# A change to a kernel

A Trainium2 kernel in raw Bass. Each change is traced through the code before it is run; then its result is given, and at the end why.

## The inputs

From the reference program:

~~~python
D_MODEL = 2048
BATCH = 1
SEQ = 256
DEPTH = 1
CHUNK = 64
N_MIXERS = 4
CONV_KERNEL = 31
LN_EPS = 1e-5
RWKV_HEAD_DIM = 64
RWKV_HEADS = D_MODEL // RWKV_HEAD_DIM
DECAY_LORA = 96
AAA_LORA = 96
GATE_LORA = 256
GN_EPS = 64e-5
SHORT_KERNEL = 3
FOX_HEAD_DIM = 128
FOX_HEADS = D_MODEL // FOX_HEAD_DIM
Q_BLOCK = 128
D_FF = 4 * D_MODEL
RMS_EPS = 1e-6
HEAD_DIM = 128
N_GDN_HEADS = 8
N_MOBA_HEADS = 8
GDN_WIDTH = N_GDN_HEADS * HEAD_DIM
MOBA_WIDTH = N_MOBA_HEADS * HEAD_DIM
MIX_WIDTH = GDN_WIDTH + MOBA_WIDTH
IN_PROJ_WIDTH = 4 * GDN_WIDTH + 2 * N_GDN_HEADS + 3 * MOBA_WIDTH
GDN_CONV = 4
GDN_CHUNK = 64
MOBA_BLOCK = 256
MOBA_TOPK = 3
MOBA_Q_CHUNK = 64
REL_BUCKETS = 32
REL_MAX_DIST = 128
MEM_LEN = 256
N_XATTN_HEADS = 4
XATTN_WIDTH = N_XATTN_HEADS * HEAD_DIM
D_FF_2 = 5632
FFN_CONV = 3
EPS = 1e-6
NEG = -1e30
_drawn_inputs = setup_inputs
def setup_inputs(seed=0):
    out = dict(first_inputs(seed))
    for name, value in second_inputs(seed + 1).items():
        if name != "x":
            out[name + "_2"] = value
    return out
def setup_inputs(seed=0):
    import zlib
    import numpy as np
    out = dict(_drawn_inputs(seed))
    spreads = {}
    factors = {'norm1_g': 3.925,
     'norm2_g': 2.963,
     'cc_b_in': 3.185,
     'cc_ln_g': 3.297,
     'cc_ln_b': 3.362,
     'mix_norm_g_2': 3.254,
     'gdn_norm_g_2': 8.0,
     'moba_norm_g_2': 4.376,
     'xattn_norm_g_2': 8.0,
     'mem_norm_g_2': 8.0,
     'ffn_norm_g_2': 12.363,
     'ffn_conv_b_2': 18.167,
     'final_norm_g_2': 7.895}
    for name, (base, spread) in spreads.items():
        noise = np.random.default_rng([zlib.crc32(name.encode()), seed]).standard_normal(out[name].shape)
        drawn = base * np.exp(spread * noise) if base else spread * noise
        out[name] = __import__('jax').numpy.asarray(drawn.astype(out[name].dtype))
    for name, factor in factors.items():
        out[name] = (out[name] * factor).astype(out[name].dtype)
    return out
~~~

## The kernel

This version passes the check below. Parts that the changes do not touch are left out, as marked.

~~~python
from contextlib import ExitStack
import numpy as np
import concourse.bass as bass
from concourse import mybir
F32 = mybir.dt.float32
F32R = mybir.dt.float32r
ALU = mybir.AluOpType
ACT = mybir.ActivationFunctionType
AX = mybir.AxisListType
P = 128
T = 256
TT = T // P
D = 2048
KT = D // P
COLS = 512
CT = COLS // P
PAIR = COLS // 2
PT = PAIR // P
SLOT_K = 2
DFF = 8192
MLP_CHUNK = 1024
DFF2 = 5632
CONV_K = 31
GDN_K = 4
FFN_K = 3
HD = 128
NG = 8
NM = 8
NX = 4
CHUNK = 64
NCH = T // CHUNK
GW = NG * HD
NEG = -1e30
RAW = 4
SPLIT = 4
BUCKETS = 32
TURN_AFTER = 7
N_MLP = DFF // MLP_CHUNK
N_FFN = DFF2 // COLS
def rel_buckets(distance):
    max_exact = BUCKETS // 2
    nf = np.maximum(distance, 1).astype(np.float32)
    large = max_exact + (np.log(nf / np.float32(max_exact)) / np.float32(np.log(128 / max_exact))
# ... lines 44 to 50 stand in the diff
    i, j = np.arange(P)[:, None], np.arange(P)[None, :]
# ... lines 52 to 57 stand in the diff
    }
    out = {k: v.astype(np.float32) for k, v in out.items()}
    out["causal_neg"] = np.where(same & (i >= j), 0, NEG).astype(np.float32)
    i, j = i[:BLOCK], j[:, :BLOCK]
    blocks = [i == j]
    for n in range(1, 6):
        m = ((i >> n) == (j >> n)) & (((i >> (n - 1)) & 1) == 1) & (((j >> (n - 1)) & 1) == 0)
        blocks += [m, m.T] if n == 1 else [m.T]
    blocks = np.concatenate(blocks + [np.zeros((BLOCK, BLOCK), bool)], axis=1).astype(np.float32)
    for n in range(2):
        out[f"blocks_{n + 1}"] = np.tile(blocks[:, n * P:(n + 1) * P], (P // BLOCK, 1))
    return np.stack([out[k] for k in MASKS], axis=1)
def bucket_rows():
    distance = 255 - np.arange(BIAS_W)
    hot = (rel_buckets(np.maximum(distance, 0))[None, :] == np.arange(BUCKETS)[:, None]).astype(np.float32)
    neg = np.where(distance >= 0, 0, NEG).astype(np.float32)
    return hot, np.broadcast_to(neg, (NM, BIAS_W)).copy()
VECTORS = [("norm1_g", 16), ("norm2_g", 16), ("cc_b_in", 32), ("cc_dw_b", 16), ("cc_ln_g", 16),
           ("cc_ln_b", 16), ("cc_b_out", 16), ("final_g", 16), ("mix_norm_g_2", 16), ("gdn_norm_g_2", 1),
           ("moba_norm_g_2", 1), ("xattn_norm_g_2", 16), ("mem_norm_g_2", 16), ("ffn_norm_g_2", 16),
           ("ffn_conv_b_2", 44), ("final_norm_g_2", 16)]
FILTERS = [("cc_dw", 16, CONV_K), ("gdn_conv_w_2", 24, GDN_K), ("ffn_conv_w_2", 44, FFN_K)]
def columns():
    at, n = {}, 0
    for name, tiles in VECTORS:
        at[name] = n
        n += tiles
    for name, tiles, taps in FILTERS:
        at[name] = n
        n += tiles * taps
    return at, n
COL, N_COLS = columns()
class Signal:
    def __init__(self, handle, step=1):
        self.handle, self.step, self.count, self.values, self.rehearsing = handle, step, 0, {}, True
    def mark(self, *key):
        self.count += self.step
        if key:
            self.values[key] = self.count
        return self.handle, self.step
    def note(self, *key):
        self.values[key] = self.count
    def at(self, *key):
        if self.rehearsing:
            return self.handle, self.values.get(key, 1)
        return self.handle, self.values[key]
    def last(self):
        return self.handle, self.count
class Ring:
    def __init__(self, buffers):
        self.buffers, self.n, self.holder, self.place, self.given = buffers, 0, {}, {}, {}
    def take(self, *key):
        i = self.n % len(self.buffers)
        self.n += 1
        before = self.holder.get(i)
        self.holder[i], self.place[key] = key, i
        return self.buffers[i], self.given.get(before, [])
    def at(self, *key):
        return self.buffers[self.place.get(key, 0)]
# ... lines 117 to 170 left out
EARLY = KT // SLOT_K * 2
WARM = 5
WIDE_K = SLOT_K * COLS // PAIR
class Kernel:
    def __init__(self, nc, stack, dram):
        self.nc, self.stack, self.dram = nc, stack, dram
        self.signals = []
        self.pe_done, self.act_done, self.dve_done, self.pool_done = (
            self.new_signal(n) for n in ("pe_done", "act_done", "dve_done", "pool_done"))
        self.w_landed = [self.new_signal(f"w_landed{i}", 16) for i in range(RAW)]
        self.x_landed = [self.new_signal(f"x_landed{n}", 16) for n in range(KT // PT)]
        self.mem_landed = [self.new_signal(f"mem_landed{g}", 16) for g in range(CT)]
        self.w_early = [self.new_signal(f"w_early{i}", 16) for i in range(SPLIT)]
        self.landed = {n: self.new_signal(f"{n}_landed", 16) for n in (
            "masks", "columns", "more masks", "filters", "one_hot", "bias_neg", "rel_bias", "w_ba", "heads", "bias")}
        self.bias_stored, self.x_stored = self.new_signal("bias_stored", 16), self.new_signal("x_stored", 16)
        self.buffers()
        self.plan()
        self.rings = [self.acc, self.bank, self.sq, self.tmp, self.gate, self.glu, self.ffn_pad, self.ffn_gate] = [
            Ring(b) for b in (self.acc_buf, self.bank_buf, self.sq_buf, self.tmp_buf, self.gate_buf, self.glu_buf,
                              self.ffn_pad_buf, self.ffn_gate_buf)]
        self.rewind()
    def new_signal(self, name, step=1):
        self.signals.append(Signal(self.stack.enter_context(self.nc.semaphore(name)), step))
        return self.signals[-1]
    def sbuf(self, name, shape, dt=F32, stack=None):
        return (stack or self.stack).enter_context(self.nc.sbuf_tensor(name, shape, dt))[:]
    def psum(self, name, shape):
        return self.stack.enter_context(self.nc.psum_tensor(name, shape, F32))[:]
    def col(self, name, i, n=1):
        return self.cols[:, COL[name] + i:COL[name] + i + n]
    def m(self, name):
        return self.mask[:, MASKS.index(name), :]
    def block_mask(self, name):
        n = BLOCK_MASKS.index(name)
        at = n * BLOCK % P
        return self.m(f"blocks_{n * BLOCK // P + 1}")[:, at:at + BLOCK]
    def buffers(self):
        self.x = self.sbuf("x_residual", [P, KT, T])
        with ExitStack() as early:
            self.normed = self.sbuf("h_plain", [P, KT, T], F32, early)
        self.h = side_by_side(self.sbuf("h_operand", [P, KT, 2, T], F32R))
        self.mem_k = self.sbuf("mem_k", [P, NX, T])
        self.mem_v = self.sbuf("mem_v", [P, TT, NX * HD])
        self.w_raw = [self.sbuf(f"w_raw{i}", [P, SLOT_K, COLS]) for i in range(RAW)]
        with ExitStack() as early:
            self.mem_in = self.sbuf("mem_in", [P, KT, T], F32, early)
        self.w_hi = [self.sbuf(f"w_hi{i}", [P, SLOT_K, COLS], F32R) for i in range(SPLIT)]
        with ExitStack() as early:
            self.w_first = [self.sbuf(f"w_first{i}", [P, SLOT_K, COLS], F32, early) for i in range(SPLIT)]
        self.w_lo = [self.sbuf(f"w_lo{i}", [P, SLOT_K, COLS], F32R) for i in range(SPLIT)]
        self.sq_buf = [self.sbuf("squares", [P, CT, T])]
        self.tmp_buf = [self.sbuf(f"scratch{i}", [P, CT, T]) for i in range(2)]
        self.square_sum = [b.rearrange("p k t -> p (k t)") for b in self.tmp_buf]
        rows = self.sbuf("rows", [P, 2, T])
        self.row = {norm: rows[:, i % 2, :] for i, norm in enumerate(NORMS)}
# ... lines 227 to 233 stand in the diff
            sb = lambda name, shape, dt=F32: self.sbuf(name, shape, dt, first)
            with ExitStack() as early:
                self.mem_scaled, self.squares = (self.sbuf(n, [P, KT, T], F32, early) for n in ("mem_scaled", "first_squares"))
            with ExitStack() as early:
                self.sbuf("below_conv_hi", [P, KT, T], F32R, early)
                conv_hi = self.sbuf("conv_hi", [P, KT, T], F32R, early)
            hidden = sb("mlp_hidden", [P, KT, 2, T], F32R)
            self.u = sb("conv_out", [P, KT, T])
            self.gate_buf = [sb(f"gate{i}", [P, PT, T]) for i in range(2)]
            self.glu_buf = [sb(f"glu{i}", [P, PT, CONV_K - 1 + T]) for i in range(3)]
            self.mean, self.mem_col = sb("mean", [P, T]), sb("mem_column", [P, TT])
            self.conv_operand = Operand(conv_hi, sb("conv_lo", [P, KT, T], F32R))
        first, second = (b.rearrange("p k t -> p (k t)") for b in self.tmp_buf)
        self.hot, self.neg, self.rel = first[0:BUCKETS, 0:BIAS_W], second[0:NM, 0:BIAS_W], second[0:BUCKETS, COLS:COLS + NM]
        self.inputs = [self.sbuf(f"heads{g}", [P, 4, CT, T]) for g in range(2)]
# ... lines 249 to 262 stand in the diff
            self.ba_rows = sb("ba_rows", [2 * NG, T])
            self.w_ba = sb("w_ba", [P, KT * 2 * NG])
            self.w_ba_hi, self.w_ba_lo = (sb(n, [P, KT * 2 * NG + P - 2 * NG], F32R) for n in ("w_ba_hi", "w_ba_lo"))
        self.sbuf("below_mid", [P, below_mid + TT * CT * P])
        self.mid = side_by_side(self.sbuf("mid_operand", [P, KT, 2, T], F32R))
        self.q_t, self.k_t, self.z = ([x[:, n] for x in self.inputs] for n in range(3))
        by_token = lambda x: x.rearrange("p k t -> p (k t)").rearrange("p (t h n) -> p t h n", t=TT, h=CT)
        self.v_beta = self.o = [by_token(x[:, 3]) for x in self.inputs]
        self.z_tok = [by_token(z) for z in self.z]
        self.mq, self.mk = self.q_t, self.k_t
        self.decay, self.a, self.a_t, self.u_t, self.qk_t = ([self.work[:, n, t] for t in range(TT)] for n in range(5))
        flat = lambda n: self.work[:, n].rearrange("p t h n -> p (t h n)")
        by_block = lambda x: x.rearrange("p (s t h n) -> p s t h n", t=TT, h=CT, n=BLOCK)
        self.inv_u = by_block(flat(0)[:, 0:CT * P])
        self.y = by_block(flat(0)[:, CT * P:CT * P + CT * P // 2])
        self.sums_by_row = flat(1)[:, 0:2 * T]
        self.qk_squares = [flat(n).rearrange("p (h t) -> p h t", h=CT) for n in (1, 2)]
        off = self.sq_buf[0].rearrange("p k t -> p (k t)")
        self.a_blocks, self.off = by_block(off[:, 0:CT * P]), by_block(off[:, CT * P:CT * P + CT * P // 2])
        self.kb, self.kd = (by_token(b) for b in self.tmp_buf)
        self.bias_sb = self.work[:, 0:2].rearrange("p a t h n -> p (a t h n)").rearrange("p (h j) -> p h j", h=NM)
        self.moba_e = [flat(2), flat(3), flat(4)]
        self.cross_q = self.inputs[0][:, 0]
        self.cross_e = [x.rearrange("p k t -> p (k t)") for x in (*(self.inputs[1][:, 1 + i] for i in range(3)), self.inputs[0][:, 1])]
        self.cross_small = self.inputs[1][:, 0].rearrange("p k t -> p (k t)")[:, 0:NX * 3 * TT].rearrange(
            "p (h a t) -> p h a t", h=NX, a=3)
        self.cross_col = self.inputs[1][:, 0].rearrange("p k t -> p (k t)")[:, NX * 3 * TT:NX * 3 * TT + TT]
        spare = self.inputs[1].rearrange("p a k t -> p (a k t)")
        wide = FFN_K - 1 + T
        self.ffn_pad_buf = [spare[:, i * CT * wide:(i + 1) * CT * wide].rearrange("p (k t) -> p k t", k=CT) for i in range(2)]
        self.ffn_gate_buf = [self.inputs[0][:, 2 + i] for i in range(2)]
        ct = MLP_CHUNK // P
        self.mlp_mid = [side_by_side(hidden[:, i * ct:(i + 1) * ct]) for i in range(2)]
        self.ffn_mid = [side_by_side(self.mid.both[:, i * CT:(i + 1) * CT]) for i in range(FFN_MID)]
        self.w_raw_wide, self.w_hi_wide, self.w_lo_wide = (
            [w.rearrange("p k n -> p (k n)").rearrange("p (k n) -> p k n", n=PAIR) for w in ws] for ws in (self.w_raw, self.w_hi, self.w_lo))
    def rewind(self):
        for s in self.signals:
            s.count = 0
        for r in self.rings:
            r.n, r.holder = 0, {}
        self.pe_beside, self.act_beside, self.dve_beside, self.pool_beside = (Threads() for _ in range(4))
    def plan(self):
        d = self.dram
        self.parts, self.slots, self.on_pool, self.order = [], {}, [], {}
        def product(key, name, col, pool, k0=0, n=D):
            first = len(self.parts)
            for r in range(k0, k0 + n, SLOT_K * P):
                self.parts.append([d[name][r:r + SLOT_K * P, col:col + COLS].rearrange("(k p) n -> p k n", p=P)])
            self.slots[key] = range(first, len(self.parts))
            self.on_pool += [pool and i % pool == 0 for i in self.slots[key]]
        def wide(key, name, col, k0=0, n=D, in_turn=False):
            steps, rows = [], range(k0, k0 + n, WIDE_K * P)
            for s, half in [(s, half) for s in range(len(rows)) for half in range(2)] if in_turn else [
                    (s, half) for half in range(2) for s in range(len(rows))]:
                steps.append((half, s, len(self.parts)))
                c = col + half * PAIR
                self.parts.append([d[name][rows[s]:rows[s] + WIDE_K * P, c:c + PAIR].rearrange("(k p) n -> p k n", p=P)])
                self.on_pool.append(False)
            self.order[key] = [(half, s, i, s == len(rows) - 1) for half, s, i in steps]
        for b in range(D // PAIR):
            first = len(self.parts)
            for r in range(0, D, SLOT_K * P):
# ... lines 326 to 345 left out
        for b in MOBA_BLOCKS:
            product(("moba", b), "w_in_2", 4 * GW + 2 * NG + b * COLS, 0)
        for g in range(2):
            product(("w_in", 3, g), "w_in_2", 3 * GW + g * COLS, 0)
        for half, b in W_OUT_ORDER:
            product(("w_out", half, b), "w_out_2", b * COLS, 0, half * GW, GW)
        wide(("xq",), "w_xq_2", 0)
        for b, half in XO_ORDER:
# ... lines 354 to 473 left out
    for half, s, i, last in k.order[key]:
# ... lines 475 to 498 left out
    for half, s, i, last in k.order[key]:
# ... lines 500 to 504 left out
    for half, s, i, last in k.order[key]:
# ... lines 506 to 510 left out
    for half, s, i, last in k.order[key]:
# ... lines 512 to 593 left out
def pe_total(k, pe, norm):
# ... lines 595 to 598 left out
    pe.matmul(bank[:, 0:T], k.m("ones"), k.square_sum[0][:, 0:T], start=True, stop=True).then_inc(*k.pe_done.mark("total", norm))
def act_row(k, act, norm, row_free):
# ... lines 601 to 603 left out
    act.activation(k.row[norm], k.bank.at("total", norm)[:, 0:T], ACT.Sqrt, bias=k.eps[:, 0:1], scale=1.0 / D).then_inc(
# ... lines 605 to 612 left out
        done = dve.scalar_tensor_tensor(out=out[:, t, :], in0=src[:, t, :], scalar=k.col(gain, g * CT + t), in1=k.row[norm],
                                        op0=ALU.mult, op1=ALU.mult)
# ... lines 615 to 634 left out
def dve_residual(k, dve, key, b, acc, before, bias=None):
# ... lines 636 to 641 left out
        done = dve.tensor_tensor(x, x, y, ALU.add)
# ... lines 643 to 651 left out
def act_prepare(k, act, norm, b, x, target_free, made, gain, half=None):
# ... lines 653 to 656 left out
        done = act.activation(x.hi[:, n, :], k.x[:, n, :], ACT.Copy, scale=gain_column(k, gain, n))
    done.then_inc(*k.act_done.mark("hi", norm, b, half))
    k.act_done.note("hi", norm, b)
def dve_prepare(k, dve, norm, b, gain, x, half=None):
    dve.wait_ge(*k.act_done.at("hi", norm, b, half))
    for n in tiles_of(b, half):
        done = dve.scalar_tensor_tensor(out=x.lo[:, n, :], in0=k.x[:, n, :], scalar=gain_column(k, gain, n),
                                        in1=x.hi[:, n, :].bitcast(F32), op0=ALU.mult, op1=ALU.subtract)
# ... lines 665 to 696 left out
def pool_conformer(k, pool):
    for i, v in enumerate([1e-6, 1e-5, 128e-6]):
        pool.memset(k.eps[:, i:i + 1], v).then_inc(*k.pool_done.mark("eps"))
    for buf in k.glu_buf:
        pool.memset(buf[:, :, 0:CONV_K - 1], 0.0).then_inc(*k.pool_done.mark("glu padded"))
def pe_sum_of_squares(k, pe, norm, n_before):
# ... lines 703 to 708 left out
    pe.matmul(bank[:, 0:T], k.m("ones"), k.squares[:, 0, :], start=True, stop=True).then_inc(*k.pe_done.mark("total", norm))
# ... lines 710 to 720 left out
def pe_conformer(k, pe):
# ... lines 722 to 725 left out
    def mem_column():
# ... lines 727 to 731 left out
        for t in range(TT):
            done = pe.transpose(bank[:, cut(t)], k.row["mem_norm"][:, cut(t)], k.m("identity"))
        done.then_inc(*k.pe_done.mark("mem column"))
        yield
    def bias_rows():
# ... lines 737 to 743 left out
        pe.matmul(bank[0:NM, 0:BIAS_W], k.rel, k.hot, start=True, stop=True).then_inc(*k.pe_done.mark("bias rows"))
        yield
    def add_to_mean(b):
# ... lines 747 to 749 left out
        for n in range(CT):
            t, rows = b * PT + n, slice(n * STRIP, (n + 1) * STRIP)
            done = pe.matmul(bank[rows, 0:T], k.m("ones")[:, 0:STRIP], k.u[:, t, :], start=b == 0, stop=b == D // PAIR - 2)
        if b == D // PAIR - 2:
            done.then_inc(*k.pe_done.mark("strips of mean"))
# ... lines 755 to 768 left out
    def sums_of_layer_norm():
# ... lines 770 to 774 left out
        for t in range(PT):
            done = pe.matmul(bank[:, 0:T], k.m("ones"), k.squares[:, t, :], start=t == 0, stop=t == PT - 1)
# ... lines 777 to 785 left out
    def mean():
        pe.wait_ge(*k.act_done.at("strips of mean"))
        pe.matmul(k.bank.at("mean")[:, T:2 * T], k.m("ones"), k.mean, start=True, stop=True).then_inc(*k.pe_done.mark("mean"))
# ... lines 789 to 795 left out
def act_conformer(k, act):
    d = k.dram
    act.dma_start(k.cols[:, 0:COL["cc_dw"]], d["feature_columns"][:, 0:COL["cc_dw"]]).then_inc(*k.landed["columns"].mark(0))
    act.wait_ge(*k.pool_done.at("eps"))
    act.activation(k.mem_col[:, 0:1], k.eps[:, 0:1], ACT.Sqrt).then_inc(*k.act_done.mark())
# ... lines 801 to 809 left out
    def root(norm):
        act.wait_ge(*k.pe_done.at("total", norm))
        act.activation(k.row[norm], k.bank.at("total", norm)[:, 0:T], ACT.Sqrt, bias=k.eps[:, 0:1], scale=1.0 / D).then_inc(
# ... lines 813 to 856 left out
    for b in range(D // PAIR):
# ... lines 858 to 863 left out
        if b == 6:
            act.wait_ge(*k.bias_stored.at("one row"))
            act.dma_start(d["bias_rows"][:, 1:, :], d["bias_rows"][:, 0:1, :].broadcast_to([NM, P - 1, BIAS_W])).then_inc(
# ... lines 867 to 878 left out
    act.wait_ge(*k.pe_done.at("strips of mean"))
    act.activation(k.mean, k.bank.at("mean")[:, 0:T], ACT.Copy).then_inc(*k.act_done.mark("strips of mean"))
# ... lines 881 to 888 left out
    act.activation(k.row["layer_norm"], k.bank.at("variance")[:, 0:T], ACT.Sqrt, bias=k.eps[:, 1:2], scale=1.0 / D).then_inc(
# ... lines 890 to 910 left out
def dve_conformer(k, dve):
# ... lines 912 to 925 left out
    def bias_rows():
        dve.wait_ge(*k.pe_done.at("bias rows"))
        dve.wait_ge(*k.landed["bias_neg"].at(0))
        dve.tensor_tensor(k.neg, k.neg, k.bank.at("bias rows")[0:NM, 0:BIAS_W], ALU.add).then_inc(*k.dve_done.mark("bias rows"))
# ... lines 930 to 1043 left out
        before = [k.act_done.at("squares", "norm1", b), k.x_landed[PT * b].at(0), k.x_landed[PT * b + 1].at(0)]
# ... lines 1045 to 1121 left out
        before = [k.dve_done.at("added", "w2", c - 1, b, half)] if c else [k.act_done.at("squares", "norm2", b)]
# ... lines 1123 to 1138 left out
def pe_two_norms(k, pe):
# ... lines 1140 to 1142 left out
    for n, name in enumerate(("mix_norm", "final1")):
        pe.wait_ge(*k.dve_done.at("sums", name))
        done = pe.matmul(bank[:, n * T:(n + 1) * T], k.m("ones"), k.square_sum[n][:, 0:T], start=True, stop=True)
    done.then_inc(*k.pe_done.mark("total", "mix_norm"))
    yield
def act_two_norms(k, act):
# ... lines 1149 to 1151 left out
    act.activation(r1, k.bank.at("total", "mix_norm")[:, 0:T], ACT.Sqrt, bias=k.eps[:, 0:1], scale=1.0 / D).then_inc(
        *k.act_done.mark("root", "final1"))
    act.wait_ge(*k.dve_done.at("mean of scaled squares"))
    act.activation(r2, r2, ACT.Sqrt, bias=k.eps[:, 0:1], scale=1.0 / D).then_inc(*k.act_done.mark("root", "mix_norm"))
    yield
def dve_two_norms(k, dve):
# ... lines 1158 to 1163 left out
    dve.tensor_tensor(r2, r2, r1, ALU.mult).then_inc(*k.dve_done.mark("mean of scaled squares"))
# ... lines 1165 to 1176 left out
def pe_gates(k, pe):
    n = 2 * NG
# ... lines 1179 to 1184 left out
    for t in range(TT):
        done = pe.transpose(bank[:, cut(t)], k.row["mix_norm"][:, cut(t)], k.m("identity"))
# ... lines 1187 to 1206 left out
    for t in range(TT):
        done = pe.transpose(bank[:, t * n:(t + 1) * n], k.ba_rows[:, cut(t)], k.m("identity")[0:n, 0:n])
# ... lines 1209 to 1213 left out
    bank, free = k.bank.take("sums of g")
# ... lines 1215 to 1217 left out
    for t in range(TT):
        pe.matmul(bank[:, t * NG:(t + 1) * NG], k.m("cumsum"), k.g[:, t, :], start=True, stop=True)
        pe.matmul(bank[:, (TT + t) * NG:(TT + t + 1) * NG], k.m("same_chunk"), k.g[:, t, :], start=True, stop=True)
    ends, free = k.bank.take("ends of odd chunks")
    for f in free:
        pe.wait_ge(*f)
    for odd, at in ((0, bank[:, NCH * NG:]), (1, ends)):
        r = half_of(odd)
        for t in range(TT):
            done = pe.matmul(at[:, t * NG:(t + 1) * NG], k.m("ones")[r], k.g[r, t, :], start=True, stop=True)
    done.then_inc(*k.pe_done.mark("sums of g"))
    yield
def act_gates(k, act):
    n = 2 * NG
# ... lines 1232 to 1255 left out
    act.activation(k.beta, k.ba[:, :, 0:NG], ACT.Exp, scale=-1.0).then_inc(*k.act_done.mark("beta exp"))
# ... lines 1257 to 1262 left out
    act.activation(ab, ab, ACT.Ln, bias=k.m("ones")[:, 0:1]).then_inc(*k.act_done.mark("softplus log"))
# ... lines 1264 to 1266 left out
    act.wait_ge(*k.pe_done.at("sums of g"))
    act.wait_ge(*k.dve_done.at("cum"))
    for odd, src in ((0, k.bank.at("sums of g")[:, NCH * NG:]), (1, k.bank.at("ends of odd chunks"))):
        act.activation(k.ends[:, :, odd, :], src[:, 0:TT * NG].rearrange("p (t n) -> p t n", t=TT), ACT.Exp).then_inc(
            *k.act_done.mark("ends"))
    k.bank.give(("ends of odd chunks",), k.act_done)
    act.wait_ge(*k.dve_done.at("k_decay log"))
    act.activation(k.k_decay, k.k_decay, ACT.Exp).then_inc(*k.act_done.mark("k_decay"))
    act.activation(k.grown, k.cum, ACT.Exp).then_inc(*k.act_done.mark("gates"))
    yield
def dve_gates(k, dve):
    n = 2 * NG
# ... lines 1279 to 1283 left out
    wide = lambda v: v.unsqueeze(1).broadcast_to([P, TT, NG])
# ... lines 1285 to 1287 left out
    dve.tensor_tensor(e, k.ba[:, :, NG:2 * NG], wide(k.dt_bias), ALU.add).then_inc(*k.dve_done.mark("a plus bias"))
    dve.wait_ge(*k.act_done.at("beta exp"))
    dve.tensor_scalar(k.beta, k.beta, 1.0, None, ALU.add).then_inc(*k.dve_done.mark())
    dve.wait_ge(*k.dve_done.last())
    dve.reciprocal(k.beta, k.beta).then_inc(*k.dve_done.mark("beta"))
    dve.wait_ge(*k.act_done.at("softplus log"))
# ... lines 1294 to 1301 left out
    bank = k.bank.at("sums of g")
    upto = bank[:, 0:TT * NG].rearrange("p (t n) -> p t n", t=TT)
    whole = bank[:, TT * NG:2 * TT * NG].rearrange("p (t n) -> p t n", t=TT)
    dve.wait_ge(*k.pe_done.at("sums of g"))
    dve.tensor_copy(k.cum, upto).then_inc(*k.dve_done.mark("cum"))
    dve.wait_ge(*k.act_done.at("ends"))
    dve.wait_ge(*k.dve_done.last())
    dve.tensor_tensor(k.k_decay, whole, k.cum, ALU.subtract).then_inc(*k.dve_done.mark("k_decay log"))
    k.bank.give(("sums of g",), k.dve_done)
# ... lines 1311 to 1322 left out
def pe_delta(k, pe, g):
# ... lines 1324 to 1335 left out
    bank = open_bank("sums of squares", g)
    for n, name in enumerate("qk"):
        pe.wait_ge(*k.act_done.at("squares", name, g))
        for h in heads:
            done = pe.matmul(bank[h * STRIP:(h + 1) * STRIP, n * T:(n + 1) * T], k.m("ones")[:, 0:STRIP], k.qk_squares[n][:, h, :],
                             start=True, stop=True)
    done.then_inc(*k.pe_done.mark("sums of squares", g))
    yield
    bank = open_bank("sums turned", g)
    pe.wait_ge(*k.act_done.at("rows of sums", g))
    for n in range(2 * TT):
        done = pe.transpose(bank[:, cut(n)], k.sums_by_row[:, cut(n)], k.m("identity"))
    done.then_inc(*k.pe_done.mark("sums turned", g))
    yield
    for t in range(TT):
        bank = open_bank("rows", g, t)
        pe.wait_ge(*k.dve_done.at("logs by column", g, t))
        for r in HALVES:
            done = pe.matmul(by_head(bank)[r, :, r], k.m("ones")[r, 0:CHUNK], k.u_t[t][r, :, r], start=True, stop=True)
# ... lines 1355 to 1367 left out
    for t in range(TT):
        if t:
# ... lines 1370 to 1372 left out
            for j, h, r in in_blocks:
                done = pe.matmul(bank[r, 0, j, h, :], k.a[j][r, h, r], k.m("identity")[r, r], start=True, stop=True)
            done.then_inc(*k.pe_done.mark("a turned", g))
            bank = by_block(open_bank("a across", g))
            for j, h, first, second in in_pairs:
                done = pe.matmul(bank[first, 1, j, h, :], k.a[j][second, h, first], k.m("identity")[second, second], start=True,
# ... lines 1379 to 1382 left out
        for h in heads:
            done = pe.transpose(bank[:, cut(h)], k.qk_t[t][:, h, :], k.m("identity"))
        done.then_inc(*k.pe_done.mark("qk turned", g, t))
        yield
    for t in range(TT):
        bank = open_bank("k turned", g, t)
        for h in heads:
            done = pe.transpose(bank[:, cut(h)], kt[:, h, cut(t)], k.m("identity"))
# ... lines 1391 to 1446 left out
            last_carried, last_read = a, b
        if carry:
            last_carried.then_inc(*k.pe_done.mark("carried", g, carry))
        if read:
            last_read.then_inc(*k.pe_done.mark("inter", g, read))
    def grown(c):
        t, r = c // TT, half_of(c)
        bank = open_bank("grown", g, c)
        if c:
            pe.wait_ge(*k.dve_done.at("v new", g, c))
        else:
            pe.wait_ge(*k.act_done.at("v", g, t))
        pe.wait_ge(*k.act_done.at("kd", g, t))
        for h in heads:
            done = pe.matmul(bank[:, cut(h)], k.kd[r, t, h, :], k.a[t][r, h, :], start=True, stop=True)
        done.then_inc(*k.pe_done.mark("grown", g, c))
    def intra(t):
        bank = open_bank("intra", g, t)
        pe.wait_ge(*k.dve_done.at("v new", g, 2 * t + 1))
        pe.wait_ge(*k.act_done.at("qk turned", g, t))
        for h in heads:
            done = pe.matmul(bank[:, cut(h)], k.qk_t[t][:, h, :], k.a[t][:, h, :], start=True, stop=True)
        done.then_inc(*k.pe_done.mark("intra", g, t))
    grown(0)
    yield
    from_state(1, None)
    yield
    grown(1)
    intra(0)
    yield
    from_state(2, 1)
    yield
    grown(2)
    yield
    from_state(3, 2)
    from_state(None, 3)
    yield
    intra(1)
    yield
    yield from idle(3)
def act_delta(k, act, g):
    heads = range(CT)
    hs = slice(g * CT, (g + 1) * CT)
    if g:
        act.wait_ge(*k.pe_done.at("intra", 0, 1))
        act.wait_ge(*k.dve_done.at("normed o", 0))
    for n, (name, x) in enumerate((("q", k.q_t[g]), ("k", k.k_t[g]))):
        act.wait_ge(*k.act_done.at("silu", g, n))
        act.activation(k.qk_squares[n], x, ACT.Square).then_inc(*k.act_done.mark("squares", name, g))
    yield
    act.wait_ge(*k.pe_done.at("sums of squares", g))
    act.activation(k.sums_by_row, k.bank.at("sums of squares", g), ACT.Copy).then_inc(*k.act_done.mark("rows of sums", g))
    k.bank.give(("sums of squares", g), k.act_done)
    act.wait_ge(*k.dve_done.at("g"))
    for t in range(TT):
        for h in heads:
# ... lines 1503 to 1508 stand in the diff
    act.wait_ge(*k.pe_done.at("sums turned", g))
    act.activation(k.logs[:, 0, :, hs], logs[0], ACT.Ln, bias=k.eps[:, 2:3], scale=float(HD)).then_inc(*k.act_done.mark())
    act.activation(k.logs[:, 1, :, hs], logs[1], ACT.Ln, bias=k.eps[:, 0:1]).then_inc(*k.act_done.mark("logs", g))
    k.bank.give(("sums turned", g), k.act_done)
    act.wait_ge(*k.act_done.last())
    act.activation(k.unit[:, :, :, hs], k.logs[:, :, :, hs], ACT.Exp, scale=-0.5).then_inc(*k.act_done.mark("unit", g))
    yield
    for t in range(TT):
        d = k.decay[t]
        act.wait_ge(*k.dve_done.at("decay log", g, t))
        for h in heads:
            act.activation(d[:, h, :], d[:, h, :], ACT.Exp, bias=k.cum[:, t, g * CT + h:g * CT + h + 1]).then_inc(
                *k.act_done.mark("decay", g, t))
    yield
    yield
    yield
    for t in range(TT):
        if t:
            act.wait_ge(*k.pe_done.at("a turned", g))
            act.activation(k.a_blocks[:, 0], by_block(k.bank.at("a turned", g))[:, 0], ACT.Copy).then_inc(
                *k.act_done.mark("a turned", g))
            k.bank.give(("a turned", g), k.act_done)
            act.wait_ge(*k.pe_done.at("a across", g))
            act.activation(k.a_blocks[:, 1], by_block(k.bank.at("a across", g))[:, 1], ACT.Copy).then_inc(
                *k.act_done.mark("a across", g))
            k.bank.give(("a across", g), k.act_done)
        act.wait_ge(*k.pe_done.at("qk turned", g, t))
        act.activation(k.qk_t[t], by_head(k.bank.at("qk turned", g, t)), ACT.Copy).then_inc(*k.act_done.mark("qk turned", g, t))
        k.bank.give(("qk turned", g, t), k.act_done)
        yield
    for t in range(TT):
        bank = k.bank.at("k turned", g, t)
        act.wait_ge(*k.pe_done.at("k turned", g, t))
        act.wait_ge(*k.dve_done.at("factors", g))
        for h in heads:
            c = g * CT + h
            act.activation(k.kb[:, t, h, :], bank[:, cut(h)], ACT.Copy, scale=k.beta_decay[:, t, c:c + 1]).then_inc(
                *k.act_done.mark("kb", g, t))
        for h in heads:
            c = g * CT + h
            act.activation(k.kd[:, t, h, :], bank[:, cut(h)], ACT.Copy, scale=k.k_decay[:, t, c:c + 1]).then_inc(
                *k.act_done.mark("kd", g, t))
        k.bank.give(("k turned", g, t), k.act_done)
    yield
    for n in LEVELS:
        act.wait_ge(*k.pe_done.at("y", g, n))
        if n > 2:
            act.wait_ge(*k.pe_done.at("step", g, n - 1))
        act.activation(k.y, by_block(k.bank.at("y", g, n))[:, 0:1], ACT.Copy).then_inc(*k.act_done.mark("y", g, n))
        k.bank.give(("y", g, n), k.act_done)
        yield
        yield
    for t in range(TT):
        act.wait_ge(*k.pe_done.at("v", g, t))
        act.activation(k.a[t], by_head(k.bank.at("v", g, t)), ACT.Copy).then_inc(*k.act_done.mark("v", g, t))
        k.bank.give(("v", g, t), k.act_done)
        act.wait_ge(*k.pe_done.at("w", g, t))
        act.activation(k.a_t[t], by_head(k.bank.at("w", g, t)), ACT.Copy).then_inc(*k.act_done.mark("w", g, t))
        k.bank.give(("w", g, t), k.act_done)
    yield
    def inter(t):
        bank, rows = k.bank.at("inter", g, t), slice(0, P) if t else slice(CHUNK, P)
        act.wait_ge(*k.pe_done.at("inter", g, 2 * t + 1))
        for h in heads:
            c = g * CT + h
            act.activation(k.o[g][rows, t, h, :], bank[rows, cut(h)], ACT.Copy, scale=k.grown[rows, t, c:c + 1]).then_inc(
                *k.act_done.mark("inter", g, t))
        k.bank.give(("inter", g, t), k.act_done)
    yield
    yield
    yield
    inter(0)
    yield
    yield
    inter(1)
    yield
    yield
    for t in range(TT):
        act.wait_ge(*k.dve_done.at("o", g, t))
        for h in heads:
            c = g * CT + h
            act.activation(k.decay[t][:, h, :], k.o[g][:, t, h, :], ACT.Square, accum_out=k.o_small[:, 0, t, c:c + 1]).then_inc(
                *k.act_done.mark("o squares", g))
    yield
    root = k.o_small[:, 0, :, hs]
    act.wait_ge(*k.dve_done.at("o sums", g))
    act.activation(root, root, ACT.Ln, bias=k.eps[:, 0:1], scale=1.0 / HD).then_inc(*k.act_done.mark())
    act.wait_ge(*k.act_done.last())
    act.activation(root, root, ACT.Exp, scale=-0.5).then_inc(*k.act_done.mark("o roots", g))
    yield
    yield
def dve_delta(k, dve, g):
    heads = range(CT)
    hs = slice(g * CT, (g + 1) * CT)
    yield
# ... lines 1604 to 1618 stand in the diff
    dve.tensor_tensor(k.beta_unit[:, :, hs], k.beta[:, :, hs], unit_k, ALU.mult).then_inc(*k.dve_done.mark("beta unit", g))
    dve.tensor_tensor(k.k_decay[:, :, hs], k.k_decay[:, :, hs], unit_k, ALU.mult).then_inc(*k.dve_done.mark())
    dve.wait_ge(*k.dve_done.at("beta unit", g))
    dve.tensor_tensor(k.beta_decay[:, :, hs], k.beta_unit[:, :, hs], k.grown[:, :, hs], ALU.mult).then_inc(
        *k.dve_done.mark("factors", g))
    yield
    for t in range(TT):
        dve.wait_ge(*k.pe_done.at("rows", g, t))
        dve.tensor_tensor(k.decay[t], four(k.m("causal_neg")), by_head(k.bank.at("rows", g, t)), ALU.subtract).then_inc(
            *k.dve_done.mark("decay log", g, t))
        k.bank.give(("rows", g, t), k.dve_done)
    yield
    for t in range(TT):
        bank = k.bank.at("kk", g, t)
        dve.wait_ge(*k.pe_done.at("kk", g, t))
        dve.wait_ge(*k.pe_done.at("sums turned", g))
        dve.wait_ge(*k.act_done.at("decay", g, t))
        for h in heads:
            c = g * CT + h
            done = dve.scalar_tensor_tensor(out=k.a[t][:, h, :], in0=bank[:, cut(h)], scalar=k.beta_unit[:, t, c:c + 1],
                                            in1=k.decay[t][:, h, :], op0=ALU.mult, op1=ALU.mult)
        done.then_inc(*k.dve_done.mark("a", g, t))
        k.bank.give(("kk", g, t), k.dve_done)
        dve.wait_ge(*k.pe_done.at("qk", g, t))
        dve.tensor_tensor(k.qk_t[t], by_head(k.bank.at("qk", g, t)), k.decay[t], ALU.mult).then_inc(*k.dve_done.mark("qk", g, t))
        k.bank.give(("qk", g, t), k.dve_done)
        yield
    inv, u = (k.inv_u[:, n] for n in range(2))
    flat = lambda x: x.rearrange("p t h n -> p (t h) n")
    a, u_full = k.work[:, 1], k.work[:, 3]
    dve.wait_ge(*k.dve_done.at("qk", g, 1))
    for r in BLOCKS:
        mask = k.block_mask("merge1")[r].unsqueeze(1).unsqueeze(1).broadcast_to([BLOCK, TT, CT, BLOCK])
        dve.tensor_tensor(inv[r], a[r, :, :, r], mask, ALU.mult).then_inc(*k.dve_done.mark("one below", "inv", g))
    yield
    yield
    dve.wait_ge(*k.act_done.at("a turned", g))
    dve.tensor_tensor(flat(u), flat(k.a_blocks[:, 0]), in_all(k.block_mask("merge1_t"), TT * CT), ALU.mult).then_inc(
        *k.dve_done.mark("one below", "u", g))
    dve.wait_ge(*k.dve_done.at("one below", "u", g))
    both = k.inv_u.rearrange("p s t h n -> p (s t h) n")
    dve.scalar_tensor_tensor(out=both, in0=both, scalar=-1.0, in1=in_all(k.block_mask("identity"), 2 * TT * CT), op0=ALU.mult,
                             op1=ALU.add).then_inc(*k.dve_done.mark("u", g, 1))
    k.dve_done.note("inv", g, 1)
    yield
    for n in LEVELS:
        yield
        bank = by_block(k.bank.at("step", g, n))
        dve.wait_ge(*k.pe_done.at("step", g, n))
        dve.wait_ge(*k.dve_done.at("u", g, n - 1))
        if n < 5:
            dve.tensor_tensor(k.inv_u, k.inv_u, bank, ALU.subtract).then_inc(*k.dve_done.mark("u", g, n))
            k.dve_done.note("inv", g, n)
        elif n == 5:
            dve.tensor_tensor(inv, inv, bank[:, 0], ALU.subtract).then_inc(*k.dve_done.mark("inv", g, n))
            dve.wait_ge(*k.pool_done.at("u zeros", g))
# ... lines 1675 to 1690 left out
    def grow(c):
        t, bank = c // TT, k.bank.at("grown", g, c)
        dve.wait_ge(*k.pe_done.at("grown", g, c))
# ... lines 1694 to 1702 left out
        k.bank.give(("grown", g, c), k.dve_done)
# ... lines 1704 to 1729 left out
    total, twice = k.o_small[:, 0, :, hs], k.o_small[:, 1, :, hs]
# ... lines 1731 to 1738 left out
    for t in range(TT):
        factor = k.o_small[:, 0, t, hs].unsqueeze(2).broadcast_to([P, CT, HD])
        done = dve.tensor_tensor(k.o[g][:, t], k.o[g][:, t], factor, ALU.mult)
# ... lines 1742 to 1760 left out
def pe_turn(k, pe, name, g, src, ready):
    for half in range(2):
# ... lines 1763 to 1766 left out
        for n in range(CT):
            h, t = half * 2 + n // TT, n % TT
            done = pe.transpose(bank[:, cut(n)], src(t, h), k.m("identity"))
        done.then_inc(*k.pe_done.mark(name, g, half))
def act_turned(k, act, name, g, out, gain):
    for half in range(2):
# ... lines 1773 to 1776 left out
def pe_moba(k, pe, h):
    g, own = h // CT, slice(h * HD, (h + 1) * HD)
# ... lines 1779 to 1790 left out
        done = pe.matmul(bank[:, t * P:t * P + (t + 1) * P], q[:, cut(t)], keys[:, 0:(t + 1) * P], start=True, stop=True)
# ... lines 1792 to 1797 left out
    for i, (t, n, at) in enumerate(blocks):
        done = pe.transpose(bank[:, cut(i)], e[:, at:at + P], k.m("identity"))
# ... lines 1800 to 1804 left out
    for i, (t, n, at) in enumerate(blocks):
        done = pe.matmul(bank[:, cut(t)], p_t[:, cut(i)], k.v_own[:, n, own], start=n == 0, stop=n == t)
# ... lines 1807 to 1831 left out
def dve_moba(k, dve, h):
# ... lines 1833 to 1840 left out
    for t in range(TT):
        seg = slice(t * P, t * P + (t + 1) * P)
        dve.scalar_tensor_tensor(out=e[:, seg], in0=src[:, seg], scalar=HD ** -0.5, in1=bias[:, (1 - t) * P:T], op0=ALU.mult,
# ... lines 1844 to 1860 left out
def act_moba_norm(k, act, g):
    root = k.moba_root[:, g * CT:(g + 1) * CT, :]
    act.wait_ge(*k.dve_done.at("moba sums", g))
    act.activation(root, root, ACT.Ln, scale=1.0 / HD).then_inc(*k.act_done.mark())
# ... lines 1865 to 1872 left out
def dve_moba_norm(k, dve, g):
    hs = slice(g * CT, (g + 1) * CT)
    root, total, squares = k.moba_root[:, hs, :], k.moba_small[:, hs, 1, :], k.moba_small[:, hs, 2, :]
# ... lines 1876 to 1878 left out
    dve.scalar_tensor_tensor(out=root, in0=root, scalar=HD * 1e-6, in1=squares, op0=ALU.mult, op1=ALU.add).then_inc(
# ... lines 1880 to 1882 left out
    factor = root.rearrange("p h t -> p (h t)").unsqueeze(2).broadcast_to([P, CT * TT, HD])
# ... lines 1884 to 1902 left out
def side_work(delta, head, norm):
# ... lines 1904 to 1915 left out
    yield from counted(in_turn([head(h) for h in range(CT, NM)], 3, norm(1)))
def pe_mixer(k, pe):
    def turn_v(g):
        yield from idle(TURN_AFTER - 1)
        for t in range(TT):
# ... lines 1921 to 1924 left out
            for h in range(CT):
                done = pe.transpose(bank[:, cut(h)], k.z[g][:, h, cut(t)], k.m("identity"))
# ... lines 1927 to 1950 left out
    for n, (half, b) in enumerate(W_OUT_ORDER):
        pe_product(k, pe, ("w_out", half, b), k.mid, heads_ready, k_tiles=range(half * KT // 2, (half + 1) * KT // 2),
                   held=("mixer", b), opening=half == 1, closing=half == 0)
def act_mixer(k, act):
    d = k.dram
    def start():
        act.wait_ge(*k.pe_done.at("w2", N_MLP - 1, CT - 1))
        act.wait_ge(*k.dve_done.at("mlp over"))
        act.dma_start(k.w_ba.rearrange("p (k n) -> p k n", k=KT),
                      d["w_in_2"][:, 4 * GW:4 * GW + 2 * NG].rearrange("(k p) n -> p k n", p=P)).then_inc(*k.landed["w_ba"].mark(0))
# ... lines 1961 to 1967 left out
    def turn_v(g):
        for t in range(TT):
            act.wait_ge(*k.pe_done.at("v turned", g, t))
            act.wait_ge(*k.dve_done.at("beta"))
            for h in range(CT):
                c = g * CT + h
                act.activation(k.v_beta[g][:, t, h, :], k.bank.at("v turned", g, t)[:, cut(h)], ACT.Copy,
                               scale=k.beta[:, t, c:c + 1]).then_inc(*k.act_done.mark("v turned", g))
# ... lines 1976 to 1986 left out
        psum, half = k.acc.at(("moba", b)), k.v_own[:, :, (b - 4) * COLS:(b - 3) * COLS]
# ... lines 1988 to 1993 left out
    def delta(g):
        yield from act_delta(k, act, g)
        if g:
# ... lines 1997 to 1999 left out
            skew = bass.AP(d["bias_rows"].tensor, P - 1, [[BIAS_W - 1, P], [P * BIAS_W, NM], [1, T]])
# ... lines 2001 to 2023 left out
    for half, b in W_OUT_ORDER:
        act_product(k, act, ("w_out", half, b),
                    None if half else (lambda: act_next(k, act, "xattn_norm", b, k.h, ("w_in", 3, 1), ("w_out", 0, b), "xattn_norm_g_2")))
def dve_mixer(k, dve):
# ... lines 2028 to 2031 left out
    def taps(g, part, out):
        for j in range(GDN_K):
            for t in range(CT):
                w = k.col("gdn_conv_w_2", (part * NG + g * CT + t) * GDN_K + j)
# ... lines 2036 to 2086 left out
    for half, b in W_OUT_ORDER:
        dve_product(k, dve, ("w_out", half, b), None if half else (lambda: add(b)))
def pool_mixer(k, pool):
    pool_wide_product(k, pool, ("w2", N_MLP - 1, CT - 1))
    def zeros():
# ... lines 2092 to 2095 left out
        for w in (k.w_ba_hi, k.w_ba_lo):
            pool.memset(w[:, KT * 2 * NG:].bitcast(F32), 0.0).then_inc(*k.pool_done.mark("w_ba padded"))
# ... lines 2098 to 2107 left out
def pe_cross(k, pe):
# ... lines 2109 to 2119 left out
    def turned(h):
        bank = open_bank("cross", "turned", h)
        pe.wait_ge(*k.dve_done.at("cross", "shares", h))
        for n in range(TT):
            for t in range(TT):
                i, at = n * TT + t, t * T + n * P
                done = pe.transpose(bank[:, cut(i)], k.cross_e[h][:, at:at + P], k.m("identity"))
        done.then_inc(*k.pe_done.mark("cross", "turned", h))
    def out(h):
# ... lines 2129 to 2131 left out
        for n in range(TT):
            done = pe.matmul(bank[:, 0:T], k.mem_v[:, n, h * HD:(h + 1) * HD], k.cross_e[h][:, 512 + n * T:512 + (n + 1) * T],
                             start=n == 0, stop=n == TT - 1)
        done.then_inc(*k.pe_done.mark("cross", "out", h))
    def first_heads():
# ... lines 2137 to 2142 left out
        for t in range(TT):
            done = pe.transpose(bank[:, cut(t)], k.row["xattn_norm"][:, cut(t)], k.m("identity"))
# ... lines 2145 to 2156 left out
    for n, (b, half) in enumerate(XO_ORDER):
# ... lines 2158 to 2165 left out
def act_cross(k, act):
# ... lines 2167 to 2187 left out
    def first_heads():
        yield from idle(4)
        act.activation(k.token_col[:, 0:1], k.eps[:, 0:1], ACT.Exp).then_inc(*k.act_done.mark())
        act.wait_ge(*k.pe_done.at("cross column"))
        columns = k.bank.at("cross column")[:, 0:T].rearrange("p (t n) -> p t n", t=TT)[:, :, 0]
        act.activation(k.cross_col, columns, ACT.Copy, scale=HD ** -0.5).then_inc(*k.act_done.mark("cross column"))
# ... lines 2194 to 2202 left out
    for half, s, i, last in k.order["xq",]:
# ... lines 2204 to 2215 left out
    for n, (b, half) in enumerate(XO_ORDER):
# ... lines 2217 to 2271 left out
    for half, s, i, last in k.order["xq",]:
# ... lines 2273 to 2286 left out
    for n, (b, half) in enumerate(XO_ORDER):
# ... lines 2288 to 2298 left out
def pe_ffn(k, pe):
# ... lines 2300 to 2315 left out
    pe.matmul(bank[:, 0:T], k.m("ones"), k.square_sum[0][:, 0:T], start=True, stop=False, skip_group_check=True)
    for t in range(CT):
        if t % PT == 0:
            pe.wait_ge(*k.act_done.at("squares", "final2", CT - 1, t // PT))
        done = pe.matmul(bank[:, 0:T], k.m("ones"), k.tmp_buf[1][:, t, :], start=False, stop=t == CT - 1, skip_group_check=True)
    done.then_inc(*k.pe_done.mark("total", "final2"))
def act_ffn(k, act):
# ... lines 2323 to 2363 left out
        for half in range(2):
            gained(b, tiles_of(b, half))
        yield
    def over(p, b, half):
# ... lines 2368 to 2371 left out
        if b == 0 and half == 0:
            act.activation(k.token_col[:, 0:1], k.eps[:, 0:1], ACT.Sqrt).then_inc(*k.act_done.mark())
# ... lines 2374 to 2427 left out
        before = [k.dve_done.at("added", "ffn_down", p - 1, b, half)] if p else [k.act_done.at("squares", "ffn_norm", b)]
# ... lines 2429 to 2461 left out
        for half in range(2):
# ... lines 2463 to 2540 left out
def kernel(**inputs):
# ... lines 2542 to 2549 left out
    dram["bias_rows"] = nc.dram_tensor("bias_rows", [NM, P, BIAS_W], F32, kind="Internal").ap()
# ... lines 2551 to 2553 left out
~~~

## The check

Each version is built for the chip and then run in the instruction-level simulator with its race detector on. The run must end, and the outputs must be finite and agree with the reference within bounds. A version can fail by a data race, a semaphore race, a deadlock, NaN or inf, wrong values, a read of memory that it has not written, or a refusal by the build. The simulator fills memory that was never written with NaN and refuses most reads of bytes that still belong to an earlier tile.

## Change 1, to the kernel above

~~~diff
--- before.py
+++ after.py
@@ -44,7 +44,7 @@
                          * np.float32(BUCKETS - max_exact)).astype(np.int32)
     return np.where(distance < max_exact, distance, np.minimum(large, BUCKETS - 1))
 BLOCK = 32
-MASKS = ["identity", "ones", "cumsum", "same_chunk", "causal_neg", "blocks_1", "blocks_2"]
+MASKS = ["identity", "ones", "cumsum", "same_chunk", "causal_neg", "blocks_1", "blocks_2", "half_identity"]
 BLOCK_MASKS = ["identity", "merge1"] + [f"merge{n}_t" for n in range(1, 6)]
 BIAS_W = 384
 def masks():
@@ -52,6 +52,7 @@
     same = (i // CHUNK) == (j // CHUNK)
     out = {
         "identity": i == j,
+        "half_identity": (i == j) * 0.5,
         "ones": np.ones((P, P), bool),
         "cumsum": same & (i <= j),
         "same_chunk": same,
@@ -227,7 +228,7 @@
         self.double_gain = self.sbuf("double_gain", [P, KT])
         self.mask = self.sbuf("masks", [P, len(MASKS), P])
         self.cols = self.sbuf("feature_columns", [P, N_COLS])
-        self.eps = self.sbuf("epsilons", [P, 3])
+        self.eps = self.sbuf("epsilons", [P, 4])
         self.acc_buf = [self.psum(f"product{i}", [P, 2 * 512]) for i in range(2)]
         self.bank_buf = [self.psum(f"small{i}", [P, 512]) for i in range(4)]
         with ExitStack() as first:
@@ -249,14 +250,14 @@
         with ExitStack() as second:
             sb = lambda name, shape, dt=F32: self.sbuf(name, shape, dt, second)
             self.dt_bias, self.a_log = sb("dt_bias", [P, NG]), sb("a_log", [P, NG])
-            self.beta, self.g, self.cum, self.grown, self.k_decay, self.beta_unit, self.beta_decay, self.half_log = (
-                sb(n, [P, TT, NG]) for n in ("beta", "log_decay", "cum", "grown", "k_decay", "beta_unit", "beta_decay", "half_log"))
+            self.beta, self.g, self.cum, self.grown, self.k_decay, self.beta_unit, self.beta_decay = (
+                sb(n, [P, TT, NG]) for n in ("beta", "log_decay", "cum", "grown", "k_decay", "beta_unit", "beta_decay"))
             self.logs, self.unit, self.o_small = (sb(n, [P, 2, TT, NG]) for n in ("logs", "unit", "o_small"))
             self.small = sb("gate_small", [P, 3, TT, NG])
             self.ba, self.token_col = sb("ba", [P, TT, 2 * NG]), sb("token_column", [P, TT])
             self.moba_small, self.moba_root = sb("moba_small", [P, NM, 3, TT]), sb("moba_root", [P, NM, TT])
             self.v_own = sb("moba_v", [P, TT, NM * HD])
-            below_mid = 2 * NG + 8 * TT * NG + 3 * 2 * TT * NG + 3 * TT * NG + TT * 2 * NG + TT + NM * 3 * TT + NM * TT + TT * NM * HD
+            below_mid = 2 * NG + 7 * TT * NG + 3 * 2 * TT * NG + 3 * TT * NG + TT * 2 * NG + TT + NM * 3 * TT + NM * TT + TT * NM * HD
             self.work = sb("delta_work", [P, 5, TT, CT, P])
             self.state, self.ends = sb("state", [P, CT, HD]), sb("last_decay", [P, TT, 2, NG])
             self.pad = sb("conv_pad", [P, CT, GDN_K - 1 + T])
@@ -1503,6 +1504,7 @@
             c = g * CT + h
             act.activation(k.u_t[t][:, h, :], k.m("cumsum"), ACT.Copy, scale=k.g[:, t, c:c + 1]).then_inc(
                 *k.act_done.mark("g by column", g, t))
+    act.activation(k.eps[:, 3:4], k.eps[:, 2:3], ACT.Ln).then_inc(*k.act_done.mark("table of logarithms", g))
     yield
     bank = k.bank.at("sums turned", g).rearrange("p (n t h r) -> p n t h r", n=2, t=TT, h=CT)
     logs = [bank[:, n, :, :, 0] for n in range(2)]
@@ -1604,15 +1606,13 @@
     yield
     dve.wait_ge(*k.act_done.at("gates"))
     dve.wait_ge(*k.act_done.at("logs", g))
-    dve.tensor_scalar(k.half_log[:, :, hs], k.logs[:, 1, :, hs], 0.5, None, ALU.mult).then_inc(*k.dve_done.mark("half log", g))
     unit_q, unit_k = k.unit[:, 0, :, hs], k.unit[:, 1, :, hs]
-    dve.wait_ge(*k.dve_done.at("half log", g))
     for t in range(TT):
         dve.wait_ge(*k.act_done.at("g by column", g, t))
         for h in heads:
             c = g * CT + h
             u = k.u_t[t][:, h, :]
-            done = dve.scalar_tensor_tensor(out=u, in0=k.m("identity"), scalar=k.half_log[:, t, c:c + 1], in1=u, op0=ALU.mult,
+            done = dve.scalar_tensor_tensor(out=u, in0=k.m("half_identity"), scalar=k.logs[:, 1, t, c:c + 1], in1=u, op0=ALU.mult,
                                             op1=ALU.add)
         done.then_inc(*k.dve_done.mark("logs by column", g, t))
     dve.wait_ge(*k.act_done.at("unit", g))
~~~

### Trace

1. The diff, in order.
- `MASKS` gains an eighth entry, `"half_identity"`, at index 7.
- `masks()` gains `(i == j) * 0.5`. SBUF tile `masks` grows from [P,7,128] to [P,8,128].
- `epsilons` grows from [P,3] to [P,4].
- `half_log` leaves the second stack, and `below_mid` goes from `8 * TT * NG` to `7 * TT * NG`.
- `act_delta` gains an `Ln` from `eps[:, 2:3]` to `eps[:, 3:4]`, with a new `act_done` mark.
- `dve_delta` loses the `half_log` multiply, its mark and its wait. The `u_t` update now takes `half_identity` and the scalar `k.logs[:, 1, t, c:c + 1]`.

2. Host mask. The entry is built while `i`, `j` are [P,1] and [1,P], before `i, j = i[:BLOCK], j[:, :BLOCK]`, so it is [128,128]. The line `v.astype(np.float32)` converts it. `np.stack([out[k] for k in MASKS], axis=1)` gives [128,8,128]. Indices 0 to 6 keep their places, so `block_mask` still finds `blocks_1` and `blocks_2` at 5 and 6.

3. Who writes slot 7 on chip? The loads count on `landed["masks"]` and `landed["more masks"]`, and their lines are left out, as is the DRAM declaration in `kernel`. Whether the second load runs to the end of the tile is not visible, and no printed line bounds it at seven. Is DVE ordered after it? DVE waits `act_done.at("g by column", g, t)`, and those ACT instructions read `k.m("cumsum")`. DVE also waits `pe_done.at("sums of g")`, whose matmuls read `cumsum` and `same_chunk`. If slot 7 lands with the same load as slots 2 to 6, these chains put it before the DVE read.

4. Space, in bytes per partition. Common part: x 16384, h 32768, mem_k and mem_v 8192, w_raw, w_hi and w_lo 49152, squares 4096, scratch 8192, rows 2048, double_gain 64, masks 8 × 512 = 4096, columns 994 × 4 = 3976, eps 16. The sum is 128984.
 The first stack adds 32768 + 16384 + 4096 + 6864 + 1024 + 8 + 16384 = 77528.
 The last layout adds inputs 32768, below_mid 9672, one work plane 4096 and mid 32768, which is 79304. The peak is 208288. The Trainium skill's SBUF page gives about 208 KiB usable, so about 4,500 remain. The early overlays return their space (for example 32768 against hidden's equal 32768). Small alignment padding does not consume that margin.

5. Does `mid` still start where it should? Items below `work` in the second stack: 64 + 7 × 64 + 384 + 192 + 128 + 8 + 192 + 64 + 8192 = 9672 bytes. The new `below_mid` in elements is 16 + 112 + 96 + 48 + 32 + 2 + 48 + 16 + 2048 = 2418, times four is 9672. `mid` therefore still begins after exactly one work plane. Both sides dropped by 64.

6. Everything after `half_log` moved 64 bytes down relative to the first stack. Does some buffer newly overlap a first-phase one? From the shared base, `v_own` is now 34248 to 42440, inside `conv_out` (32768 to 49152) as before. Work planes start at 42440, 46536, 50632, 54728 and 58824, touching `conv_out`, gate, glu, and the mean/mem_column/conv_lo tail. With 64 added, each plane touches the same set. State and later buffers lie in `conv_lo` either way. No new pair of lifetimes arises.

7. The new ACT instruction. Input `eps[:, 2:3]` holds 128e-6, the third value in `enumerate([1e-6, 1e-5, 128e-6])`. ACT waited `pool_done.at("eps")` at the start of `act_conformer`, and `at` returns the last of the three marks. `Ln` of that is about -9, finite. Output column 3 is inside the widened tile, fp32 SBUF to SBUF, which ScalarE may do. Pool does not initialise column 3, but no printed line reads it.

8. Can the g = 1 write of column 3 clash with that of g = 0? After the g = 0 write, the same generator marks the two logs and executes `act.wait_ge(*k.act_done.last())`, a count above the new mark. The earlier write is complete long before g = 1. Columns 0 to 2, read as biases, are different bytes.

9. Counts. The extra mark raises later ACT values by one per group, and the removed DVE mark lowers later DVE values. Both are taken through `mark` and `at`, so waits follow. The printed code has no other user of `"half log"` or `k.half_log`. The new `Ln` carries no wait, so it adds no edge to a cycle. Whichever table load it causes is placed by the build for its function.

10. The new scalar. ACT writes `k.logs[:, 1, :, hs]` and marks `("logs", g)`. DVE still executes `dve.wait_ge(*k.act_done.at("logs", g))` before the loop. For g = 0, t = 0, h = 0 it reads column 0. For g = 0, t = 1, h = 3 it reads column 3. For g = 1, t = 1, h = 3 it reads column 7, inside `hs` = 4:8. Group 1 writes only 4:8, so group 0's columns are not overwritten. The following ACT `Exp` only reads logs. The operand is a [P,1] fp32 scalar, and both tensor inputs start at partition 0, so the quadrant hazard of the VectorE page does not arise.

11. What did the removed DVE self-wait also cover? The VectorE page warns that same-engine read-after-write needs a wait.
- `beta` feeds `beta_unit`. After the reciprocal marked `"beta"`, `dve_gates` copies `cum` and executes `dve.wait_ge(*k.dve_done.last())`, which is at least that mark.
- `k_decay` was last written by ACT's `Exp`, marked before `"gates"`, which DVE waits on.
- `grown` is that very `"gates"` instruction.
- `unit_k` is under the kept wait on `("unit", g)`.
- `u_t` was last written by ACT's `"g by column"`, still waited on. For g = 1, ACT wrote it after waiting `("normed o", 0)` on DVE and `("intra", 0, 1)` on PE.
- `beta_decay` keeps its wait on `"beta unit"`.
Nothing depended on the removed wait alone.

12. Values. Before: 1 × (0.5 × log) + u on the diagonal. Now: (0.5 × log) + u. The scale by one half is exact, so the results agree. Off the diagonal, zero times a finite log is zero. The log is finite because the `Ln` adds a bias of 1e-6 to a sum of squares. PE then reads `u_t` after `("logs by column", g, t)`, still marked on the last head.

13. Forecast. No race, missing wait, overlap or numeric change was found. The riskiest new access is the DVE read of mask slot 7. Its order is closed by the wait on `"g by column"` behind `cumsum`; its coverage rests on unseen load lines, which leaves a modest doubt of an unwritten read. Space closes with about 4,500 bytes to spare. A pass is expected.

Verdict before the run: it passes the check (chance of passing: 90 in 100).

### Result

The version passed the check. It also gave the right result on a Trainium2 chip.

## Why change 1 passed

A near version failed with a data race:

~~~text
RaceCondition: Single-core race (core 0)
WRITE(mid_operand) without proper synchronization with prior op READ(delta_work) which is PE instruction #9075, but this WRITE is only synchronized with PE instructions through #9074.
Prior Instruction I-10529 :  PE Matmult wait:S[act_done]>=845 out=[dt.float32@small3_set:[[512, 128], [1, 128]]] in=[dt.float32@masks_set:[[1024, 128], [1, 128]], dt.float32@delta_work_set+3072:[[5120, 128], [1, 128]]] start_tensor_calc=True stop_tensor_calc=True is_transpose=True tile_size=(128, 128) tile_position=(0, 0) 
[cut]
~~~

From that version to this one:

~~~diff
--- before.py
+++ after.py
@@ -229,5 +229,5 @@
         self.mask = self.sbuf("masks", [P, len(MASKS), P])
         self.cols = self.sbuf("feature_columns", [P, N_COLS])
-        self.eps = self.sbuf("epsilons", [P, 3])
+        self.eps = self.sbuf("epsilons", [P, 4])
         self.acc_buf = [self.psum(f"product{i}", [P, 2 * 512]) for i in range(2)]
         self.bank_buf = [self.psum(f"small{i}", [P, 512]) for i in range(4)]
@@ -258,5 +258,5 @@
             self.moba_small, self.moba_root = sb("moba_small", [P, NM, 3, TT]), sb("moba_root", [P, NM, TT])
             self.v_own = sb("moba_v", [P, TT, NM * HD])
-            below_mid = 2 * NG + 8 * TT * NG + 3 * 2 * TT * NG + 3 * TT * NG + TT * 2 * NG + TT + NM * 3 * TT + NM * TT + TT * NM * HD
+            below_mid = 2 * NG + 7 * TT * NG + 3 * 2 * TT * NG + 3 * TT * NG + TT * 2 * NG + TT + NM * 3 * TT + NM * TT + TT * NM * HD
             self.work = sb("delta_work", [P, 5, TT, CT, P])
             self.state, self.ends = sb("state", [P, CT, HD]), sb("last_decay", [P, TT, 2, NG])
@@ -265,5 +265,4 @@
             self.w_ba = sb("w_ba", [P, KT * 2 * NG])
             self.w_ba_hi, self.w_ba_lo = (sb(n, [P, KT * 2 * NG + P - 2 * NG], F32R) for n in ("w_ba_hi", "w_ba_lo"))
-        self.idle_log = self.sbuf("idle_log", [P, 1])
         self.sbuf("below_mid", [P, below_mid + TT * CT * P])
         self.mid = side_by_side(self.sbuf("mid_operand", [P, KT, 2, T], F32R))
@@ -1506,5 +1505,5 @@
             act.activation(k.u_t[t][:, h, :], k.m("cumsum"), ACT.Copy, scale=k.g[:, t, c:c + 1]).then_inc(
                 *k.act_done.mark("g by column", g, t))
-    act.activation(k.idle_log, k.eps[:, 2:3], ACT.Ln).then_inc(*k.act_done.mark("table of logarithms", g))
+    act.activation(k.eps[:, 3:4], k.eps[:, 2:3], ACT.Ln).then_inc(*k.act_done.mark("table of logarithms", g))
     yield
     bank = k.bank.at("sums turned", g).rearrange("p (n t h r) -> p n t h r", n=2, t=TT, h=CT)
~~~

The easiest place to break was the address of `mid_operand`. Removing `half_log` moves `delta_work` down 64 bytes. `mid` is placed by hand through `below_mid`, whose first part must equal the bytes below `work`. With `7 * TT * NG` it is 2418 floats, 9672 bytes, so `mid` starts exactly at plane 1. Each plane is 1024 floats, two mid tiles of 512, so tiles 0 to 3 end where plane 3 begins.

The near version kept `8 * TT * NG` and put `idle_log` in front. Neglecting padding, `mid` then starts 64 + 4 bytes, 17 floats, late, and tile 3 runs 17 floats into plane 3. The message's read is `delta_work_set+3072`, which is 3 × 1024: the first columns of plane 3. `self.moba_e` includes `flat(3)`, so the transpose is likely the MoBA one over `e[:, at:at+P]`. The message names only the write's buffer; tile 3 as the writer is likely. That write was ordered with PE only through #9074, one short of #9075.

Writing the idle logarithm to `k.eps[:, 3:4]` adds no tensor there. The deciding rule, from the code, is that `below_mid` must follow the allocations under `work`; the race report confirms it.

The trace in hindsight. Step 5 decided it: 2418 floats, 9672 bytes, `mid` "begins after exactly one work plane". It did not say why this matters, that tile edges then fall on plane edges and unprinted writers' waits rely on it; step 13 ranked mask slot 7 higher. The recounts in steps 4 and 6 hold: 208288, about 4,500, 34248 and the plane starts. Steps 3 and 13 rested on left-out load lines; the pass settles that slot 7 is written before DVE reads it. Step 6's claim of no new lifetime overlap and step 4's padding guess are settled for this build.

To carry over. When a tensor is removed from or added to a layout that another buffer overlays by a hand-counted offset, recount that offset and check that tile edges still meet the edges the waits were written for.
